# A change to a kernel

A Trainium2 kernel in raw Bass. Each change is traced through the code before it is run; then its result is given, and at the end why.

## The inputs

From the reference program:

~~~python
D_MODEL = 1024
BATCH = 1
SEQ = 256
DEPTH = 2
N_MIXERS = 4
ALPHA = (2 * DEPTH) ** 0.25
BETA = (8 * DEPTH) ** -0.25
LN_EPS = 1e-5
D_FF = 2816
FFN_HALF = 0.5
RET_HEADS = 4
RET_DK = D_MODEL // RET_HEADS
RET_DV = 2 * RET_DK
RET_CHUNK = 128
ROPE_BASE = 10000.0
RET_GN_EPS = 1e-5
S5_WIDTH = D_MODEL
S5_GROUP = 16
S5_GROUPS = S5_WIDTH // S5_GROUP
S5_STATE = 64
S5_CHUNK = 128
S5_DT_MIN = 1e-3
S5_DT_MAX = 1e-1
RW_HEAD = 64
RW_HEADS = D_MODEL // RW_HEAD
RW_DECAY_LORA = 64
RW_AAA_LORA = 64
RW_GATE_LORA = 128
RW_GN_EPS = 64e-5
RW_N_MIX = 6
LRU_WIDTH = D_MODEL
LRU_BLOCKS = 4
LRU_BLOCK = LRU_WIDTH // LRU_BLOCKS
CONV_WIDTH = 4
LRU_C = 8.0
LRU_A_MIN = 0.9
LRU_A_MAX = 0.999
kernel_name = 'hybrid_ret_s5_rwkv7_rglru_trunk'
~~~

The reference program's inputs, by name, type and shape:

~~~text
x: float32 [1, 256, 1024]
ln_g: float32 [2, 3, 1024]
ln_b: float32 [2, 3, 1024]
ffn_w1: float32 [2, 2, 1024, 2816]
ffn_w3: float32 [2, 2, 1024, 2816]
ffn_w2: float32 [2, 2, 2816, 1024]
ret_w_in: float32 [1, 1024, 6144]
ret_w_out: float32 [1, 2048, 1024]
s5_w_in: float32 [1, 1024, 1024]
s5_a_re: float32 [1, 64, 64]
s5_a_im: float32 [1, 64, 64]
s5_b_re: float32 [1, 64, 64, 16]
s5_b_im: float32 [1, 64, 64, 16]
s5_c_re: float32 [1, 64, 16, 64]
s5_c_im: float32 [1, 64, 16, 64]
s5_d: float32 [1, 1024]
s5_log_step: float32 [1, 64]
s5_w_glu: float32 [1, 1024, 1024]
s5_w_out: float32 [1, 1024, 1024]
rw_mu: float32 [0, 6, 1024]
rw_w_r: float32 [0, 1024, 1024]
rw_w_k: float32 [0, 1024, 1024]
rw_w_v: float32 [0, 1024, 1024]
rw_w0: float32 [0, 1024]
rw_w1: float32 [0, 1024, 64]
rw_w2: float32 [0, 64, 1024]
rw_a0: float32 [0, 1024]
rw_a1: float32 [0, 1024, 64]
rw_a2: float32 [0, 64, 1024]
rw_g1: float32 [0, 1024, 128]
rw_g2: float32 [0, 128, 1024]
rw_k_k: float32 [0, 1024]
rw_k_a: float32 [0, 1024]
rw_r_k: float32 [0, 16, 64]
rw_lnx_g: float32 [0, 1024]
rw_lnx_b: float32 [0, 1024]
rw_w_o: float32 [0, 1024, 1024]
lru_w_in: float32 [0, 1024, 2048]
lru_conv_w: float32 [0, 4, 1024]
lru_conv_b: float32 [0, 1024]
lru_w_a: float32 [0, 4, 256, 256]
lru_b_a: float32 [0, 1024]
lru_w_x: float32 [0, 4, 256, 256]
lru_b_x: float32 [0, 1024]
lru_lambda: float32 [0, 1024]
lru_w_out: float32 [0, 1024, 1024]
~~~

## The kernel

This version passes the check below. Parts that the changes do not touch are left out, as marked.

~~~python
from contextlib import ExitStack
import concourse.bass as bass
from concourse import mybir
ALU = mybir.AluOpType
ACT = mybir.ActivationFunctionType
F32 = mybir.dt.float32
F32R = mybir.dt.float32r
P = 128
D = 1024
T = 256
NT = T // P
KD = D // P
DFF = 2816
KF = DFF // P
BLK = 256
NB_FFN = DFF // BLK
HEADS, DK, DV = 4, 256, 512
NB_RET = (2 * HEADS * DK + 2 * HEADS * DV) // 512
ALPHA = 4.0 ** 0.25
LN_EPS = 1e-5
GN_EPS = 1e-5
CH = 2048
RING = 4
PAIRS = 32
NC = T // 2
NPOW = 7
# ... lines 27 to 33 stand in the diff
CHUNK_S5_IN, CHUNK_GLU, CHUNK_S5_OUT = 131, 135, 139
N_CHUNKS = 176
U_FFN = [0, 24, 35, 50]
U_RET, U_LAST_HEAD, U_S5_IN, U_GLU = 11, 23, 46, 48
_r = _z = 0
def _take(n, split):
    global _r, _z
    at = (_r, _z)
    _r += n
    if split:
        _z += n
    return at
# ... lines 46 to 69 left out
def build(nc, ins, out):
    ctx = ExitStack()
    with ctx:
        def sb(name, shape, dt=F32):
            return ctx.enter_context(nc.sbuf_tensor(name, shape, dt))
        def sem(name):
            return ctx.enter_context(nc.semaphore(name))
# ... lines 77 to 79 left out
        xt_hi = sb("xt_hi", [P, KD, T], F32R)
        xt_lo = sb("xt_lo", [P, KD, T], F32R)
# ... lines 82 to 88 left out
        unit = sb("unit", [P, 2, 4])
        stats = sb("stats", [P, NT, 20])
        s5_pow = sb("s5_pow", [P, 2, NPOW + 1, PAIRS])
        s5_abar = sb("s5_abar", [P, 3, PAIRS])
        s5_t = sb("s5_t", [P, KD, 16])
        s5_d = sb("s5_d", [P, KD])
# ... lines 95 to 120 left out
        ut = carve(4096, KD, T)
# ... lines 122 to 128 left out
        small = carve(0, 24, PAIRS)
        c_cmp = carve(768, 2, PAIRS, 16)
        b_in = carve(1792, 2, PAIRS, 16)
        bz = carve(2816, 4, PAIRS, 32)
        bprod = carve(6912, 2, PAIRS, 16)
        bbar = carve(7936, 2, PAIRS, 16)
        ca = carve(8960, 2, PAIRS, 16)
        bt_out = carve(9984, 2, 512)
        U = [ctx.enter_context(nc.psum_tensor(f"U{i}", [P, 512], F32)) for i in range(2)]
        TR = [ctx.enter_context(nc.psum_tensor(f"TR{i}", [P, 512], F32)) for i in range(2)]
        A = ctx.enter_context(nc.psum_tensor("A", [P, 2048], F32))
        bank = [A[:, 512 * i:512 * i + 512] for i in range(4)]
        acc = [A[:, 1024 * t:1024 * t + 1024] for t in range(2)]
        bt_dram = nc.dram_tensor("bt_dram", (KD, P, 4 * P), F32).ap()
        ca_dram = nc.dram_tensor("ca_dram", (P, 2, KD, 4 * 16), F32).ap()
        tab_dram = nc.dram_tensor("tab_dram", (KD, P, 2 * 4 * NC), F32).ap()
        raw_in = [sem(f"raw_in{i}") for i in range(RING)]
        w_hi, w_lo, out_used = sem("w_hi"), sem("w_lo"), sem("out_used")
        u_done = [sem(f"u_done{i}") for i in range(2)]
        u_free = [sem(f"u_free{i}") for i in range(2)]
        sil_done = [sem(f"sil_done{i}") for i in range(2)]
        t_done = sem("t_done")
        t_free = [sem(f"t_free{i}") for i in range(2)]
        t_hi = sem("t_hi")
        x_in = [sem(f"x_in{t}") for t in range(NT)]
        x_ready, x_scaled = sem("x_ready"), sem("x_scaled")
        gb_in, const_in = sem("gb_in"), sem("const_in")
        small_in, b_landed = sem("small_in"), sem("b_landed")
        ret_const_in = sem("ret_const_in")
        acc_done = sem("acc_done")
        out_done = sem("out_done")
        dve_chain, pool_chain = sem("dve_chain"), sem("pool_chain")
        rot_done, sc_done, sc_masked = sem("rot_done"), sem("sc_done"), sem("sc_masked")
# ... lines 162 to 167 stand in the diff
        tab_stored = [sem(f"tab_stored{i}") for i in range(2)]
        bt_in, tab_in, ct_in = ([sem(f"{k}_in{i}") for i in range(2)] for k in ("bt", "tab", "ct"))
        upad_ready, h_re, h_im = sem("upad_ready"), sem("h_re"), sem("h_im")
        zeroed, tm_ready, y_done, mask_in = sem("zeroed"), sem("tm_ready"), sem("y_done"), sem("mask_in")
        bu_done, bu_read = sem("bu_done"), sem("bu_read")
        g_re, g_im = sem("g_re"), sem("g_im")
        prod_done = [sem(f"prod_done{i}") for i in range(4)]
        y_in, act_gelu, act_hi, act_split = sem("y_in"), sem("act_gelu"), sem("act_hi"), sem("act_split")
        z_done, z_hi, z_split = sem("z_done"), sem("z_hi"), sem("z_split")
        def gt_part(gt, b, i):
            v = gt[:, 2 * b:2 * b + 2, :] if isinstance(i, int) else gt[:, bass.ds(4 * i + 2 * b, 2), :]
            return v.rearrange("p a n -> p (a n)")
# ... lines 180 to 185 left out
        def _(sp):
            def load(n, i=0, step=0):
                slot = n % RING
                if n >= RING:
                    sp.wait_ge(w_lo, n - RING + 1 + step * i)
                src = ins["wstream"][n] if step == 0 else \
                    ins["wstream"][bass.ds(n + step * i, 1), :, :].rearrange("a p n -> (a p) n")
                sp.dma_start(raw[:, slot, :], src).then_inc(raw_in[slot], 16)
            def loads(first, last):
                turns = (last - first) // RING
                with sp.Fori(0, turns) as i:
                    for k in range(RING):
# ... lines 198 to 209 stand in the diff
            sp.dma_start(c_cmp, ins["s5_c_compact"]).then_inc(b_landed, 16)
            sp.dma_start(s5_d[:, :], ins["s5_d"]).then_inc(b_landed, 16)
            loads(RING, 100)
            with sp.Fori(0, KD // 2) as i:
                for b in range(2):
                    for k in range(RING):
                        load(100 + RING * b + k, i, 2 * RING)
                    sp.wait_ge(tab_built, 2 * i + b + 1)
                    sp.dma_start(tab_dram[bass.ds(2 * i + b, 1), :, :].rearrange("a p n -> (a p) n"),
                                 tab[:, b].rearrange("p a n -> p (a n)")).then_inc(tab_stored[b], 16)
            def load_bt(kt):
                b = kt % 2
                if kt >= 2:
                    sp.wait_ge(bu_done, kt - 1)
                sp.dma_start(bt[:, b].rearrange("p a n -> p (a n)"), bt_dram[kt]).then_inc(bt_in[b], 16)
            def load_tab(kt):
                b = kt % 2
                if kt >= 2:
                    sp.wait_ge(g_im, kt - 1)
                    for m in (3, 2):
                        sp.wait_ge(prod_done[m], kt - 1)
                sp.dma_start(tab[:, b].rearrange("p a n -> p (a n)"), tab_dram[kt]).then_inc(tab_in[b], 16)
            def load_ct(kt):
                b = kt % 2
                if kt >= 2:
                    sp.wait_ge(y_done, kt - 1)
                sp.dma_start(ct[:, b, 0:2, :], ins["s5_c"][kt]).then_inc(ct_in[b], 16)
                for g in range(2):
                    half = slice(64 * g, 64 * g + 64)
                    for ri in range(2):
                        sp.dma_start(ct[half, b, 2 + ri, :].rearrange("p (i g n) -> p i g n", i=4, g=2)[:, :, g, :],
                                     ca_dram[half, ri, kt, :].rearrange("p (i n) -> p i n", i=4))\
                          .then_inc(ct_in[b], 16)
            for c in range(2):
                sp.wait_ge(tab_stored[c], 16 * KD // 2)
                sp.wait_ge(bt_out_free[c], 16 * KD // 2)
            sp.wait_ge(ca_stored, 16)
            sp.wait_ge(zeroed, 1)
            sp.dma_start(bd_mask, ins["bd_mask"]).then_inc(mask_in, 16)
# ... lines 249 to 255 left out
            for kt in range(2, KD):
                if kt + 1 < KD:
# ... lines 258 to 261 left out
            for t in range(NT):
                for h in range(2):
                    cols = slice(512 * h, 512 * h + 512)
                    sp.wait_ge(x_ready, 4 * 5 + 2 * t + h + 1)
                    sp.dma_start(out[P * t:P * t + P, cols], x[:, t, cols]).then_inc(out_done, 16)
            sp.wait_ge(out_done, 16 * 2 * NT)
        @block.tensor
        def _(pe):
# ... lines 270 to 277 left out
            def in_pair(n, u, i=0, du=0, between=None, l=None):
                for t in range(NT):
# ... lines 280 to 283 left out
                    for c in range(2):
# ... lines 285 to 288 left out
                        for k in range(4):
# ... lines 290 to 292 left out
                            last = product(U[t][:, :], xt_hi[:, kd, tok], xt_lo[:, kd, tok], b_hi, b_lo,
                                           kd == 0, kd == KD - 1)
                            if kd == KD - 1:
# ... lines 296 to 298 left out
            def out_chunks(ns, k0, k_last, between=None):
                for t in range(NT):
                    tok = slice(P * t, P * t + P)
                    for half in range(2):
                        for c, n in enumerate(ns):
# ... lines 304 to 343 left out
                                            sil[:, t, P * j:P * j + P], ident[:, :])
                last.then_inc(t_done, 1)
            def ffn(f, l, extra=None):
                n, u = CHUNK_FFN[f], U_FFN[f]
                in_pair(n, u, l=l)
                with pe.Fori(0, (NB_FFN - 1) // 2) as i:
                    for b in (1, 2):
                        in_pair(n + 2 * b, u + b, i, 2, between=lambda: transpose_g(f, b - 1, i))
                n += 2 * NB_FFN
                def gt_ready(b):
                    r = TR_FFN[f][0] + b
                    pe.wait_ge(t_free[r % 2], r // 2 + 1)
# ... lines 356 to 370 stand in the diff
                        last = pe.transpose(TR[r % 2][:, P * m:P * m + P],
# ... lines 372 to 377 stand in the diff
                for pair in range(PAIRS):
                    i, kt = pair % 4, pair // 4
                    for ri in range(2):
                        last = pe.matmul(TR[r % 2][32 * i:32 * i + 32, 16 * kt:16 * kt + 16],
                                         bz[:, 2 + ri, pair, :], c_cmp[:, ri, pair, :],
                                         start=ri == 0, stop=ri == 1)
                last.then_inc(t_done, 1)
            ffn(0, 0, extra=transpose_b)
            def transpose_qk(b, t):
                r = TR_QK[0] + 2 * b + t
                begin_tr(r)
# ... lines 389 to 451 left out
            ffn(1, 2)
            ffn(2, 3)
            def columns_pair(n, u, middle=None):
                for m in range(4):
# ... lines 456 to 460 left out
                    for c in range(2):
                        if m == 0:
                            pe.wait_ge(w_lo, n + c + 1)
                        for k in range(4):
# ... lines 465 to 467 left out
                            last = product(U[h][:, 256 * (m % 2):256 * (m % 2) + 256],
                                           w_hi_sb[:, at, cols], w_lo_sb[:, at, cols],
                                           xt_hi[:, kd, :], xt_lo[:, kd, :], kd == 0, kd == KD - 1)
# ... lines 471 to 489 left out
            def c_h(kt):
# ... lines 491 to 498 left out
                for ri, ready in enumerate((h_re, h_im)):
# ... lines 500 to 513 left out
            for kt in range(KD):
                c_h(kt)
                if kt + 3 < KD:
                    b_u(kt + 3)
            pe.wait_ge(act_split, KD)
            for b in range(2):
                columns_pair(CHUNK_GLU + 2 * b, U_GLU + b)
            for p in range(2):
                pe.wait_ge(z_split, 2 * (p + 1))
                out_chunks([CHUNK_S5_OUT + 2 * p, CHUNK_S5_OUT + 2 * p + 1], 4 * p, KD - 1)
            ffn(3, 5)
        @block.scalar
        def _(act):
            def prep(n, i=0, step=0, used=True):
                if n >= N_CHUNKS:
                    return
                slot = n % RING
                act.wait_ge(raw_in[slot], 16 * (n // RING + 1) + 4 * step * i)
                if not used:
                    act.wait_ge(out_used, n_out_used(n - RING))
                act.activation(w_hi_sb[:, slot, :], raw[:, slot, :], ACT.Copy).then_inc(w_hi, 1)
            def split_x(l, t):
                for h in range(2):
                    r = TR_X[l][0] + 2 * t + h
                    act.wait_ge(t_done, r + 1)
                    act.activation(xt_hi[:, 4 * h:4 * h + 4, P * t:P * t + P],
                                   TR[r % 2][:, :].rearrange("p (k n) -> p k n", k=4), ACT.Copy)\
                       .then_inc(t_hi, 1)
            def scale_x(l, t):
                act.activation(x[:, t, :], x[:, t, :], ACT.Copy, scale=ALPHA).then_inc(x_scaled, 1)
            def load_gb(norm):
                if norm > 0:
                    act.wait_ge(x_ready, 4 * norm)
                for j, name in enumerate(("ln_g", "ln_b")):
# ... lines 548 to 553 stand in the diff
                    prep(1)
                scale_x(l, 0)
                if l > 0:
                    prep(n + 2, used=False)
                split_x(l, 1)
                scale_x(l, 1)
                if l == 0:
                    prep(n + 2)
                prep(n + 3)
                if norm is not None:
                    load_gb(norm)
            def silu_half(u, t, i=0):
# ... lines 566 to 571 left out
            def ffn(f, l, norm, extra=None, late=None):
                n, u = CHUNK_FFN[f], U_FFN[f]
                open_stage(l, n, norm)
                if extra:
                    extra()
                silu_half(u, 0)
                with act.Fori(0, (NB_FFN - 1) // 2) as i:
                    for b in (1, 2):
                        silu_half(u + b - 1, 1, i)
                        prep(n + 2 * b + 2, i, 4)
                        prep(n + 2 * b + 3, i, 4)
                        split_g(f, b - 1, i)
                        silu_half(u + b, 0, i)
                n += 2 * NB_FFN
                silu_half(u + NB_FFN - 1, 1)
# ... lines 587 to 607 stand in the diff
                        act.wait_ge(bt_out_free[b], 16 * (kt // 2))
# ... lines 609 to 614 stand in the diff
                   .then_inc(t_free[r % 2], 1)
                act.wait_ge(p_ca, 2)
                act.dma_start(ca_dram.rearrange("p a k n -> p (a k n)"),
                              ca.rearrange("p a b n -> p (a b n)")).then_inc(ca_stored, 16)
            def ret_constants():
                for b in range(2):
                    act.wait_ge(bt_out_free[b], 16 * 4)
                act.wait_ge(ca_stored, 16)
                act.wait_ge(t_free[(TR_BT[0] + KD) % 2], (TR_BT[0] + KD) // 2 + 1)
                act.dma_start(cossin.rearrange("p a t n -> p (a t n)"), ins["cossin"]).then_inc(ret_const_in, 16)
                act.dma_start(masks.rearrange("p h a n -> p (h a n)"), ins["masks"]).then_inc(ret_const_in, 16)
            ffn(0, 0, 0, extra=s5_trig, late=store_bt)
# ... lines 627 to 676 left out
            for m in range(4, 10):
                prep(n + m, used=False)
            ffn(1, 2, 2)
            ffn(2, 3, 3)
# ... lines 681 to 689 left out
            prep(n + 2, used=False)
# ... lines 691 to 699 left out
            def pad_u(kt):
                if kt == 0:
                    act.wait_ge(u_free[0], U_S5_IN + 1)
                    act.wait_ge(zeroed, 1)
                else:
                    if kt == 2:
                        act.wait_ge(u_free[1], U_S5_IN + 2)
                    act.wait_ge(bu_done, kt)
                for i in range(4):
                    rows = slice(32 * i, 32 * i + 32)
                    last = act.activation(upad[rows, i, :], ut[rows, kt, :], ACT.Copy)
                last.then_inc(upad_ready, 1)
            take_u(0, 0)
            pad_u(0)
            take_u(0, 1)
            prep(n + 4)
            prep(n + 5)
# ... lines 717 to 722 stand in the diff
                act.wait_ge(y_in, kt + 1)
# ... lines 724 to 730 stand in the diff
                    pad_u(kt + 4)
                gelu_y(kt)
            act.wait_ge(h_im, KD)
            act.wait_ge(h_re, KD)
            load_gb(4)
            def sigmoid(b, h):
                act.wait_ge(u_done[h], n_u_done(U_GLU + b))
                if b >= 1:
                    act.wait_ge(z_done, h + 1)
                act.activation(rotin[:, h, :], U[h][:, :], ACT.Sigmoid).then_inc(u_free[h], 1)
            def split_z(b, h):
                act.wait_ge(z_done, 2 * b + h + 1)
# ... lines 743 to 754 left out
            for m in range(4, 6):
                prep(n + m, used=False)
            ffn(3, 5, 5)
        @block.vector
        def _(dve):
            chain = [0]
            n_var = [0]
            def link(ins_):
                chain[0] += 1
                ins_.then_inc(dve_chain, 1)
                dve.wait_ge(dve_chain, chain[0])
            def prep(n, i=0, step=0):
                if n >= N_CHUNKS:
                    return
                slot = n % RING
                dve.wait_ge(w_hi, n + 1 + step * i)
                dve.tensor_tensor(w_lo_sb[:, slot, :], raw[:, slot, :], w_hi_sb[:, slot, :].bitcast(F32),
                                  ALU.subtract).then_inc(w_lo, 1)
            def split(dst, hi, r, z, i=0):
                dve.wait_ge(t_hi, z + 1 + 2 * i)
                src = TR[r % 2][:, :]
                if len(dst.shape) == 3:
                    src = src.rearrange("p (k n) -> p k n", k=4)
                dve.tensor_tensor(dst, src, hi.bitcast(F32), ALU.subtract).then_inc(t_free[r % 2], 1)
# ... lines 779 to 783 left out
            def norm(k, t, factor):
# ... lines 785 to 787 left out
                for h, cols in enumerate(halves):
                    dve.wait_ge(acc_done, 4 * k + 2 * t + h + 1)
                    link(dve.scalar_tensor_tensor(out=x[:, t, cols], in0=acc[t][:, cols], scalar=factor,
                                                  in1=x[:, t, cols], op0=ALU.mult, op1=ALU.add))
                    last = dve.bn_stats(st[:, 6 * h:6 * h + 6], x[:, t, cols])
                link(last)
                link(dve.bn_aggr(st[:, 12:14], st[:, 0:12]))
                n_var[0] += 1
                dve.tensor_scalar(st[:, 14:15], st[:, 13:14], LN_EPS, None, ALU.add).then_inc(var_ready, 1)
                dve.wait_ge(gb_in, 32 * (k + 1))
                for h, cols in enumerate(halves):
                    link(dve.scalar_tensor_tensor(out=x[:, t, cols], in0=x[:, t, cols], scalar=st[:, 12:13],
                                                  in1=gb[:, 0, cols], op0=ALU.subtract, op1=ALU.mult))
                    if h == 0:
                        dve.wait_ge(rstd_ready, n_var[0])
                    dve.scalar_tensor_tensor(out=x[:, t, cols], in0=x[:, t, cols], scalar=st[:, 15:16],
                                             in1=gb[:, 1, cols], op0=ALU.mult, op1=ALU.add)\
                       .then_inc(x_ready, 1)
            def open_stage(l, n, factor):
                for t in range(NT):
                    if l > 0:
                        norm(l - 1, t, factor)
                    split_x(l, t)
                    if l == 0 and t == 0:
                        prep(0)
                        prep(1)
                prep(n + 2)
                prep(n + 3)
            def gate(u, t, i=0):
                dve.wait_ge(sil_done[t], n_sil(u) + 2 * i)
                dve.tensor_tensor(sil[:, t, :], sil[:, t, :], U[t][:, BLK:2 * BLK], ALU.mult)\
                   .then_inc(u_free[t], 1)
# ... lines 820 to 833 stand in the diff
                        prep(n + 2 * b + 2, i, 4)
                        prep(n + 2 * b + 3, i, 4)
                        split_g(f, b - 1, i)
                        gate(u + b, 0, i)
                n += 2 * NB_FFN
                gate(u + NB_FFN - 1, 1)
                prep(n + 2)
                prep(n + 3)
# ... lines 842 to 851 stand in the diff
                link(dve.tensor_scalar(small[:, 6, :], small[:, 5, :], 1.0 / TURN, ROUNDER, ALU.mult, ALU.add))
                link(dve.tensor_scalar(small[:, 7, :], small[:, 6, :], ROUNDER, None, ALU.subtract))
                src = small[:, 5, :]
                for j, part in enumerate(TURN_PARTS):
                    link(dve.scalar_tensor_tensor(out=small[:, 8 + j, :], in0=small[:, 7, :], scalar=-part,
                                                  in1=src, op0=ALU.mult, op1=ALU.add))
# ... lines 858 to 898 stand in the diff
                dve.wait_ge(u_done[t], n_u_done(U_RET + b))
                src = U[t][:, :].rearrange("p (h a n) -> p h a n", h=2, a=2)
                cos, sin = (cossin[:, j, t, :].unsqueeze(1).to_broadcast([P, 2, P]) for j in range(2))
                if b == 0 and t == 0:
                    dve.wait_ge(ret_const_in, 32)
                if b or t:
                    dve.wait_ge(rot_done, 2 * b + t)
                dve.tensor_tensor(rtmp[:, 0], src[:, :, 0], cos, ALU.mult)
                dve.tensor_tensor(rtmp[:, 1], src[:, :, 1], sin, ALU.mult)
                dve.tensor_tensor(rtmp[:, 2], src[:, :, 0], sin, ALU.mult)
                dve.tensor_tensor(rtmp[:, 3], src[:, :, 1], cos, ALU.mult).then_inc(u_free[t], 1)
# ... lines 910 to 912 left out
                dve.tensor_tensor(rot[:, :, 0, :], rtmp[:, 0], rtmp[:, 1], ALU.subtract)
                dve.tensor_tensor(rot[:, :, 1, :], rtmp[:, 2], rtmp[:, 3], ALU.add).then_inc(rot_done, 1)
# ... lines 915 to 922 left out
            def norm_head(h, t):
# ... lines 924 to 928 left out
                link(dve.bn_stats(st[:, 0:6], o))
                link(dve.bn_aggr(st[:, 12:14], st[:, 0:6]))
                n_var[0] += 1
                dve.tensor_scalar(st[:, 14:15], st[:, 13:14], GN_EPS, None, ALU.add).then_inc(var_ready, 1)
                dve.wait_ge(u_free[t], U_RET + 5 + 2 * h + 1)
                read = u_free[t] if h == HEADS - 1 else o_read
                dve.scalar_tensor_tensor(out=og[:, t, :], in0=o, scalar=st[:, 12:13], in1=g_sb[:, t, :],
                                         op0=ALU.subtract, op1=ALU.mult).then_inc(read, 1)
# ... lines 937 to 963 left out
                norm_head(HEADS - 1, t)
            split_head(HEADS - 1)
            for m in range(4, 10):
                prep(n + m)
            ffn(1, 2, 1.0)
            ffn(2, 3, 0.5)
            n = CHUNK_S5_IN
            for t in range(NT):
                norm(3, t, 0.5)
                for h in range(2):
                    r, z = (v + 2 * t + h for v in TR_X[4])
# ... lines 975 to 981 stand in the diff
                re, im = bank[2 * (kt % 2)], bank[2 * (kt % 2) + 1]
                dve.wait_ge(tab_in[kt % 2], 16 * (kt // 2 + 1))
                dve.wait_ge(bu_done, kt + 1)
                if kt >= 1:
                    dve.wait_ge(g_im, kt)
                for m, (a, w) in enumerate(((re, cos), (im, nsin), (im, cos), (re, nsin))):
                    last = tt(rotin[:, m, :], a, w, ALU.mult)
                last.then_inc(bu_read, 1)
            def recur(kt):
                dve.wait_ge(bu_read, kt + 1)
                tt(rotin[:, 0, :], rotin[:, 0, :], rotin[:, 1, :], ALU.subtract)
                link(tt(rotin[:, 2, :], rotin[:, 2, :], rotin[:, 3, :], ALU.add))
                for j, (done, used) in enumerate(((g_re, prod_done[3]), (g_im, prod_done[2]))):
                    if kt >= 1:
                        dve.wait_ge(used, kt)
                    for q in range(4):
                        pair, at = 4 * kt + q, slice(NC * q, NC * q + NC)
                        last = dve.tensor_tensor_scan(
                            gs[:, j, at], s5_abar[:, 2, pair:pair + 1].to_broadcast([P, NC]),
                            rotin[:, 2 * j, at], 0.0, ALU.mult, ALU.add)
                    last.then_inc(done, 1)
            def turn_out_re(kt):
# ... lines 1004 to 1006 left out
                tt(h_sb[:, 0, :, 1:NC + 1], *(prod[:, m, :].rearrange("p (q n) -> p q n", q=4) for m in (0, 1)),
                   ALU.add).then_inc(h_re, 1)
            def add_du(kt):
                dve.wait_ge(y_done, kt + 1)
                if kt >= 2:
                    dve.wait_ge(act_gelu, kt - 1)
                dve.scalar_tensor_tensor(out=sil[:, kt % 2, :], in0=ut[:, kt, :], scalar=s5_d[:, kt:kt + 1],
                                         in1=U[kt % 2][:, 0:256], op0=ALU.mult, op1=ALU.add)\
                   .then_inc(y_in, 1)
            def split_act(kt):
                dve.wait_ge(act_hi, kt + 1)
                tt(xt_lo[:, kt, :], ut[:, kt, :], xt_hi[:, kt, :].bitcast(F32), ALU.subtract)\
                    .then_inc(act_split, 1)
            for kt in range(KD):
                turn_in(kt)
# ... lines 1022 to 1027 stand in the diff
                    split_act(kt - 3)
            turn_out_re(KD - 1)
            for kt in (KD - 2, KD - 1):
                add_du(kt)
                split_act(kt - 1)
            split_act(KD - 1)
            n = CHUNK_GLU
            for b in range(2):
                for h in range(2):
                    k = 4 * b + 2 * h
                    dve.wait_ge(u_free[h], U_GLU + b + 1)
                    tt(gs[:, h, :], ut[:, k:k + 2, :].rearrange("p k n -> p (k n)"), rotin[:, h, :], ALU.mult)\
# ... lines 1040 to 1044 left out
                    tt(from_parity(gt_lo, k), gs[:, h, :].rearrange("p (k a c) -> p k a c", k=2, a=2),
                       from_parity(gt_hi, k).bitcast(F32), ALU.subtract)\
# ... lines 1047 to 1050 left out
            ffn(3, 5, 1.0)
# ... lines 1052 to 1054 left out
        def _(pool):
            def tt(out_, a, b, op):
                return pool.tensor_tensor(out_, a, b, op)
            chain = [0]
            def link(ins_):
                chain[0] += 1
                ins_.then_inc(pool_chain, 1)
                pool.wait_ge(pool_chain, chain[0])
            n_var = [0]
            def rsqrt(norms):
                for _ in range(norms):
                    for t in range(NT):
                        n_var[0] += 1
# ... lines 1068 to 1077 stand in the diff
                f_re, f_im = (v.unsqueeze(2).to_broadcast([P, PAIRS, 16]) for v in factor)
                for ri, other in enumerate((1, 0)):
                    tt(bprod[:, 0], f_re, a[:, ri], ALU.mult)
                    link(tt(bprod[:, 1], f_im, a[:, other], ALU.mult))
                    put(ri, bprod[:, 0], bprod[:, 1], ops[ri])
            def put_diagonal(ri, a, b, op):
                for g in range(2):
                    half = slice(64 * g, 64 * g + 64)
                    step = tt(bz[half, ri, :, 16 * g:16 * g + 16], a[half], b[half], op)
                link(step)
            abar = (s5_abar[:, 0, :], s5_abar[:, 1, :])
            times((small[:, 20, :], small[:, 21, :]), b_in,
                  lambda ri, a, b, op: link(tt(bbar[:, ri], a, b, op)))
            times(abar, bbar, put_diagonal)
            for ri in range(2):
# ... lines 1093 to 1100 stand in the diff
            tt(bprod[:, 0], abar[0].unsqueeze(2).to_broadcast([P, PAIRS, 16]), c_cmp[:, 0], ALU.mult)
            link(tt(bprod[:, 1], abar[1].unsqueeze(2).to_broadcast([P, PAIRS, 16]), c_cmp[:, 1], ALU.mult))
            link(tt(ca[:, 0], bprod[:, 0], bprod[:, 1], ALU.add))
            tt(bprod[:, 0], abar[1].unsqueeze(2).to_broadcast([P, PAIRS, 16]), c_cmp[:, 0], ALU.mult)
            link(tt(bprod[:, 1], abar[0].unsqueeze(2).to_broadcast([P, PAIRS, 16]), c_cmp[:, 1], ALU.mult))
            tt(ca[:, 1], bprod[:, 0], bprod[:, 1], ALU.subtract).then_inc(p_ca, 1)
            rsqrt(1 + HEADS + 1)
            pool.wait_ge(x_ready, 8)
            pool.memset(ct.rearrange("p a b n -> p (a b n)"), 0.0)
            pool.memset(upad.rearrange("p q n -> p (q n)"), 0.0)
            pool.memset(h_sb[:, :, :, 0:1], 0.0).then_inc(zeroed, 1)
            per_table = 3 * NPOW
            base = chain[0]
            def build_table(b, i):
                c, ns = (tab[:, b, j, :].rearrange("p (q t) -> p q t", q=4) for j in range(2))
# ... lines 1116 to 1118 left out
                one, zero = (unit[:, j, :].unsqueeze(2) for j in range(2))
                tt(c[:, :, 0:1], one, one, ALU.mult)
                tt(ns[:, :, 0:1], zero, one, ALU.mult).then_inc(pool_chain, 1)
                for k in range(NPOW):
                    m = 1 << k
                    pairs = slice(4 * b, 4 * b + 4) if isinstance(i, int) else bass.ds(8 * i + 4 * b, 4)
                    pc, pns = (s5_pow[:, j, k + 1, pairs].unsqueeze(2).to_broadcast([P, 4, m]) for j in range(2))
                    tmp = [rotin[:, j, 0:4 * m].rearrange("p (q t) -> p q t", q=4) for j in range(4)]
                    pool.wait_ge(pool_chain, at + 1 + 3 * k)
                    tt(tmp[0], c[:, :, 0:m], pc, ALU.mult)
                    tt(tmp[1], ns[:, :, 0:m], pns, ALU.mult)
                    tt(tmp[2], c[:, :, 0:m], pns, ALU.mult)
                    tt(tmp[3], ns[:, :, 0:m], pc, ALU.mult).then_inc(pool_chain, 1)
                    pool.wait_ge(pool_chain, at + 2 + 3 * k)
                    tt(c[:, :, m:2 * m], tmp[0], tmp[1], ALU.subtract).then_inc(pool_chain, 1)
                    tt(ns[:, :, m:2 * m], tmp[2], tmp[3], ALU.add)\
                        .then_inc(pool_chain if k < NPOW - 1 else tab_built, 1)
# ... lines 1136 to 1138 left out
            with pool.Fori(1, KD // 2) as i:
# ... lines 1140 to 1143 left out
            for kt in range(KD):
                cos, nsin = (tab[:, kt % 2, j, :] for j in range(2))
                for m, w, j in ((0, cos, 0), (3, nsin, 0), (1, nsin, 1), (2, cos, 1)):
# ... lines 1147 to 1153 left out
                tt(tm.rearrange("p (b n) -> p b n", b=8), s5_t[:, kt, :].unsqueeze(1).to_broadcast([P, 8, 16]),
# ... lines 1155 to 1157 left out
                tt(h_sb[:, 1, :, 1:NC + 1], *(prod[:, m, :].rearrange("p (q n) -> p q n", q=4) for m in (3, 2)),
                   ALU.subtract).then_inc(h_im, 1)
# ... lines 1160 to 1173 left out
def _lay_out(inp):
# ... lines 1175 to 1177 left out
    def ffn(i, j):
        parts.append(_chunks_in(_interleave(inp["ffn_w1"][i, j], inp["ffn_w3"][i, j], 256)))
        parts.append(_chunks_out(inp["ffn_w2"][i, j]))
    ffn(0, 0)
# ... lines 1182 to 1185 left out
    ffn(0, 1)
    ffn(1, 0)
# ... lines 1188 to 1190 left out
    ffn(1, 1)
# ... lines 1192 to 1194 left out
    step = np.broadcast_to(inp["s5_log_step"][0][:, None], (64, 64))
    a_par = np.stack([states(inp["s5_a_re"][0]), states(inp["s5_a_im"][0]), states(step)], axis=1)
# ... lines 1197 to 1199 left out
    for ri, name in enumerate(("s5_c_re", "s5_c_im")):
# ... lines 1201 to 1206 left out
    cossin = np.stack([np.cos(ang), np.sin(ang)]).astype(f)
# ... lines 1208 to 1215 left out
    return {
# ... lines 1217 to 1219 left out
        "s5_a": a_par, "s5_b": b_par, "s5_c": c.reshape(8, 128, 2, 128),
        "s5_d": inp["s5_d"][0].reshape(8, 128).T, "cossin": cossin, "masks": masks,
    }
def kernel(**inputs):
# ... lines 1224 to 1228 left out
    ins = {k: nc.dram_tensor(f"in_{k}", v.shape, F32, kind="ExternalInput").ap() for k, v in laid.items()}
    out = nc.dram_tensor("out", (T, D), F32, kind="ExternalOutput").ap()
    build(nc, ins, out)
    r = run_bass_kernel_spmd(nc, [{f"in_{k}": v for k, v in laid.items()}], core_ids=[0])
    return r.results[0]["out"].reshape(1, T, D)
~~~

## The check

Each version is built for the chip and then run in the instruction-level simulator with its race detector on. The run must end, and the outputs must be finite and agree with the reference within bounds. A version can fail by a data race, a semaphore race, a deadlock, NaN or inf, wrong values, a read of memory that it has not written, or a refusal by the build. The simulator fills memory that was never written with NaN and refuses most reads of bytes that still belong to an earlier tile.

## Change 1, to the kernel above

~~~diff
--- before.py
+++ after.py
@@ -27,7 +27,6 @@
 TURN = 6.283185307179586
 TURN_PARTS = (6.28125, 1015 / 2 ** 19, -6.516827184555041e-07)
 PI_DOWN = 3.1415925
-BZ_STEPS = 11
 ROUNDER = 12582912.0
 CHUNK_FFN = [0, 65, 98, 143]
 CHUNK_RET_IN, CHUNK_RET_OUT = 33, 57
@@ -162,6 +161,7 @@
         o_done, o_read, og_done = sem("o_done"), sem("o_read"), sem("og_done")
         var_ready, rstd_ready = sem("var_ready"), sem("rstd_ready")
         p_dt, p_theta, p_trig = sem("p_dt"), sem("p_theta"), sem("p_trig")
+        bz_ready = sem("bz_ready")
         p_f, p_ca, ca_stored = sem("p_f"), sem("p_ca"), sem("ca_stored")
         bt_out_free = [sem(f"bt_out_free{i}") for i in range(2)]
         tab_built = sem("tab_built")
@@ -198,12 +198,12 @@
                         load(first + k, i, RING)
                 for n in range(first + turns * RING, last):
                     load(n)
+            sp.dma_start(small[:, 0:3, :], ins["s5_a"]).then_inc(small_in, 16)
             sp.dma_start(x[:, 0, :], ins["x"][0:P, :]).then_inc(x_in[0], 16)
             sp.dma_start(ident[:, :], ins["ident"]).then_inc(const_in, 16)
             load(0)
             load(1)
             sp.dma_start(x[:, 1, :], ins["x"][P:T, :]).then_inc(x_in[1], 16)
-            sp.dma_start(small[:, 0:3, :], ins["s5_a"]).then_inc(small_in, 16)
             load(2)
             load(3)
             sp.dma_start(b_in, ins["s5_b"]).then_inc(b_landed, 16)
@@ -356,15 +356,18 @@
                 gt_ready(NB_FFN - 3)
                 gt_ready(NB_FFN - 2)
                 out_chunks([n], 0, KF - 1, between=lambda: transpose_g(f, NB_FFN - 1))
-                if extra:
-                    extra()
                 for p in range(5):
                     if p == 4:
                         gt_ready(NB_FFN - 1)
                     out_chunks([n + 1 + 2 * p, n + 2 + 2 * p], 2 + 4 * p, KF - 1)
-            def transpose_b():
-                pe.wait_ge(pool_chain, BZ_STEPS)
-                for kt in range(KD):
+                    if extra:
+                        extra(p)
+            def transpose_b(p):
+                if p == 0:
+                    pe.wait_ge(bz_ready, 1)
+                if p == 4:
+                    return
+                for kt in (2 * p, 2 * p + 1):
                     r = TR_BT[0] + kt
                     begin_tr(r)
                     for m in range(4):
@@ -372,6 +375,8 @@
                                             bz[:, m, 4 * kt:4 * kt + 4, :].rearrange("p a b -> p (a b)"),
                                             ident[:, :])
                     last.then_inc(t_done, 1)
+                if p < 3:
+                    return
                 r = TR_BT[0] + KD
                 begin_tr(r)
                 pe.wait_ge(p_ca, 1)
@@ -548,6 +553,8 @@
                     act.dma_start(gb[:, j, :], ins[name][norm:norm + 1, :].to_broadcast([P, D]))\
                        .then_inc(gb_in, 16)
             def open_stage(l, n, norm):
+                if l == 0:
+                    s5_exp_dt()
                 split_x(l, 0)
                 if l == 0:
                     prep(0)
@@ -587,21 +594,22 @@
                 prep(n + 2)
                 prep(n + 3)
                 split_g(f, NB_FFN - 1)
-                if late:
-                    late()
-                for m in range(4, 13):
-                    prep(n + m, used=False)
+                prep(n + 4, used=False)
+                for p in range(4):
+                    prep(n + 5 + 2 * p, used=False)
+                    prep(n + 6 + 2 * p, used=False)
+                    if late:
+                        late(p)
             def s5_exp_dt():
                 act.wait_ge(small_in, 16)
                 act.activation(small[:, 3, :], small[:, 2, :], ACT.Exp).then_inc(p_dt, 1)
             def s5_trig():
-                s5_exp_dt()
                 act.wait_ge(p_theta, 1)
                 act.activation(small[:, 11, :], small[:, 4, :], ACT.Exp)
                 act.activation(small[:, 12, :], small[:, 10, :], ACT.Sin)
                 act.activation(small[:, 13, :], small[:, 10, :], ACT.Sin, scale=0.5).then_inc(p_trig, 1)
-            def store_bt():
-                for kt in range(KD):
+            def store_bt(p):
+                for kt in (2 * p, 2 * p + 1):
                     r, b = TR_BT[0] + kt, kt % 2
                     act.wait_ge(t_done, r + 1)
                     if kt >= 2:
@@ -609,6 +617,8 @@
                     act.activation(bt_out[:, b, :], TR[r % 2][:, :], ACT.Copy).then_inc(t_free[r % 2], 1)
                     act.wait_ge(t_free[r % 2], r // 2 + 1)
                     act.dma_start(bt_dram[kt], bt_out[:, b, :]).then_inc(bt_out_free[b], 16)
+                if p < 3:
+                    return
                 r = TR_BT[0] + KD
                 act.wait_ge(t_done, r + 1)
                 act.activation(s5_t.rearrange("p k n -> p (k n)"), TR[r % 2][:, 0:16 * KD], ACT.Copy)\
@@ -717,6 +727,7 @@
             take_u(1, 0)
             pad_u(1)
             take_u(1, 1)
+            pad_u(2)
             prep(n + 6)
             prep(n + 7)
             def gelu_y(kt):
@@ -724,7 +735,6 @@
                 act.activation(ut[:, kt, :], sil[:, kt % 2, :], ACT.Gelu_apprx_tanh).then_inc(act_gelu, 1)
                 act.wait_ge(act_gelu, kt + 1)
                 act.activation(xt_hi[:, kt, :], ut[:, kt, :], ACT.Copy).then_inc(act_hi, 1)
-            pad_u(2)
             pad_u(3)
             for kt in range(KD):
                 if kt + 4 < KD:
@@ -820,14 +830,10 @@
             def split_g(f, b, i=0):
                 r, z = (v + b for v in TR_FFN[f])
                 split(gt_part(gt_lo, b, i), gt_part(gt_hi, b, i), r, z, i)
-            def ffn(f, l, factor, extra=None, late=None):
+            def ffn(f, l, factor):
                 n, u = CHUNK_FFN[f], U_FFN[f]
                 open_stage(l, n, factor)
-                if extra:
-                    extra()
                 gate(u, 0)
-                if late:
-                    late()
                 with dve.Fori(0, (NB_FFN - 1) // 2) as i:
                     for b in (1, 2):
                         gate(u + b - 1, 1, i)
@@ -842,10 +848,15 @@
                 split_g(f, NB_FFN - 1)
                 for m in range(4, 13):
                     prep(n + m)
-            are, aim, dt = small[:, 0, :], small[:, 1, :], small[:, 3, :]
             def tt(out_, a, b, op):
                 return dve.tensor_tensor(out_, a, b, op)
+            are, aim, dt = small[:, 0, :], small[:, 1, :], small[:, 3, :]
             def s5_theta():
+                dve.wait_ge(small_in, 16)
+                tt(small[:, 18, :], are, are, ALU.mult)
+                link(tt(small[:, 19, :], aim, aim, ALU.mult))
+                link(tt(small[:, 17, :], small[:, 18, :], small[:, 19, :], ALU.add))
+                link(dve.reciprocal(small[:, 17, :], small[:, 17, :]))
                 dve.wait_ge(p_dt, 1)
                 tt(small[:, 4, :], dt, are, ALU.mult)
                 link(tt(small[:, 5, :], dt, aim, ALU.mult))
@@ -858,41 +869,8 @@
                     src = small[:, 8 + j, :]
                 dve.tensor_scalar(small[:, 10, :], small[:, 10, :], -PI_DOWN, PI_DOWN, ALU.max, ALU.min)\
                    .then_inc(p_theta, 1)
-            def s5_factors():
-                s = lambda j: small[:, j, :]
-                dve.wait_ge(p_trig, 1)
-                mag, sin, sin_half = s(11), s(12), s(13)
-                cos, am1, den, t0, t1 = s(14), s(15), s(17), s(18), s(19)
-                ar, ai = s5_abar[:, 0, :], s5_abar[:, 1, :]
-                link(dve.scalar_tensor_tensor(out=t0, in0=sin_half, scalar=-2.0, in1=sin_half,
-                                              op0=ALU.mult, op1=ALU.mult))
-                link(dve.tensor_scalar(cos, t0, 1.0, None, ALU.add))
-                tt(ai, mag, sin, ALU.mult)
-                link(tt(ar, mag, cos, ALU.mult))
-                link(dve.tensor_scalar(am1, ar, 1.0, None, ALU.subtract))
-                tt(t0, are, are, ALU.mult)
-                link(tt(t1, aim, aim, ALU.mult))
-                link(tt(den, t0, t1, ALU.add))
-                link(dve.reciprocal(den, den))
-                tt(t0, am1, are, ALU.mult)
-                link(tt(t1, ai, aim, ALU.mult))
-                link(tt(t0, t0, t1, ALU.add))
-                link(tt(s(20), t0, den, ALU.mult))
-                tt(t0, ai, are, ALU.mult)
-                link(tt(t1, am1, aim, ALU.mult))
-                link(tt(t0, t0, t1, ALU.subtract))
-                link(tt(s(21), t0, den, ALU.mult))
-                dve.tensor_copy(s5_pow[:, 0, 0, :], cos)
-                link(dve.tensor_scalar(s5_pow[:, 1, 0, :], sin, -1.0, None, ALU.mult))
-                for k in range(1, NPOW + 1):
-                    c, ns = s5_pow[:, 0, k - 1, :], s5_pow[:, 1, k - 1, :]
-                    tt(t0, c, c, ALU.mult)
-                    tt(t1, ns, ns, ALU.mult)
-                    link(dve.scalar_tensor_tensor(out=s5_pow[:, 1, k, :], in0=c, scalar=2.0, in1=ns,
-                                                  op0=ALU.mult, op1=ALU.mult))
-                    link(tt(s5_pow[:, 0, k, :], t0, t1, ALU.subtract))
-                tt(s5_abar[:, 2, :], mag, mag, ALU.mult).then_inc(p_f, 1)
-            ffn(0, 0, 0.5, extra=s5_theta, late=s5_factors)
+            s5_theta()
+            ffn(0, 0, 0.5)
             def rotate(b, t):
                 if b >= 4:
                     return
@@ -975,7 +953,7 @@
                     dve.wait_ge(t_hi, z + 1)
                     tt(by_parity(xt_lo, h, t), TR[r % 2][:, :].rearrange("p (k c a) -> p k a c", k=4, a=2),
                        by_parity(xt_hi, h, t).bitcast(F32), ALU.subtract).then_inc(t_free[r % 2], 1)
-            for m in range(2, 8):
+            for m in range(2, 6):
                 prep(n + m)
             def turn_in(kt):
                 cos, nsin = (tab[:, kt % 2, j, :] for j in range(2))
@@ -1022,6 +1000,9 @@
                 if kt >= 1:
                     turn_out_re(kt - 1)
                 recur(kt)
+                if kt == 0:
+                    prep(n + 6)
+                    prep(n + 7)
                 if kt >= 2:
                     add_du(kt - 2)
                 if kt >= 3:
@@ -1068,10 +1049,41 @@
                         pool.wait_ge(var_ready, n_var[0])
                         tt(stats[:, t, 15:16], stats[:, t, 14:15], minus_half[:, :], ALU.pow)\
                             .then_inc(rstd_ready, 1)
+            are, aim = small[:, 0, :], small[:, 1, :]
+            def s5_factors():
+                s = lambda j: small[:, j, :]
+                pool.wait_ge(p_trig, 1)
+                mag, sin, sin_half = s(11), s(12), s(13)
+                cos, am1, den, t0, t1 = s(14), s(15), s(17), s(18), s(19)
+                ar, ai = s5_abar[:, 0, :], s5_abar[:, 1, :]
+                link(tt(t0, sin_half, sin_half, ALU.mult))
+                link(pool.tensor_scalar(cos, t0, -2.0, 1.0, ALU.mult, ALU.add))
+                tt(ai, mag, sin, ALU.mult)
+                link(tt(ar, mag, cos, ALU.mult))
+                link(pool.tensor_scalar(am1, ar, 1.0, None, ALU.subtract))
+                tt(t0, am1, are, ALU.mult)
+                link(tt(t1, ai, aim, ALU.mult))
+                link(tt(t0, t0, t1, ALU.add))
+                link(tt(s(20), t0, den, ALU.mult))
+                tt(t0, ai, are, ALU.mult)
+                link(tt(t1, am1, aim, ALU.mult))
+                link(tt(t0, t0, t1, ALU.subtract))
+                link(tt(s(21), t0, den, ALU.mult))
+                pool.tensor_copy(s5_pow[:, 0, 0, :], cos)
+                link(pool.tensor_scalar(s5_pow[:, 1, 0, :], sin, -1.0, None, ALU.mult))
+                for k in range(1, NPOW + 1):
+                    c, ns = s5_pow[:, 0, k - 1, :], s5_pow[:, 1, k - 1, :]
+                    tt(t0, c, c, ALU.mult)
+                    tt(t1, ns, ns, ALU.mult)
+                    link(tt(s(22), c, ns, ALU.mult))
+                    tt(s5_pow[:, 0, k, :], t0, t1, ALU.subtract)
+                    link(tt(s5_pow[:, 1, k, :], s(22), s(22), ALU.add))
+                tt(s5_abar[:, 2, :], mag, mag, ALU.mult).then_inc(p_f, 1)
             pool.memset(minus_half[:, :], -0.5)
             pool.memset(unit[:, 0, :], 1.0)
             link(pool.memset(unit[:, 1, :], 0.0))
             link(pool.memset(bz.rearrange("p a b c -> p (a b c)"), 0.0))
+            s5_factors()
             pool.wait_ge(p_f, 1)
             pool.wait_ge(b_landed, 48)
             def times(factor, a, put, ops=(ALU.subtract, ALU.add)):
@@ -1093,8 +1105,8 @@
                 for g in range(2):
                     half = slice(64 * g, 64 * g + 64)
                     step = pool.tensor_copy(bz[half, 2 + ri, :, 16 * g:16 * g + 16], bbar[half, ri])
-            link(step)
-            assert chain[0] == BZ_STEPS
+            step.then_inc(bz_ready, 1)
+            pool.wait_ge(bz_ready, 1)
             zeros = unit[:, 1, 0:1].unsqueeze(2).to_broadcast([P, PAIRS, 16])
             tt(c_cmp[:, 1], zeros, c_cmp[:, 1], ALU.subtract).then_inc(p_ca, 1)
             pool.wait_ge(p_ca, 1)
~~~

### Trace

1. The hunks, in order.
 - Constants: `BZ_STEPS` goes; semaphore `bz_ready` is added.
 - SP: the `small[:, 0:3, :]` load moves to the front.
 - PE: `extra` runs after each of five `out_chunks` calls; `transpose_b(p)` does two TR rounds per call, plus the C round at p = 3.
 - ACT: `s5_exp_dt` moves into `open_stage`; `late(p)` is spread among the preps; `pad_u(2)` goes ahead of `prep(n + 6)`.
 - DVE: `s5_theta` runs before `ffn(0, …)` and now makes rows 17 to 19; `s5_factors` leaves; preps n+6 and n+7 move behind `recur(0)`.
 - Pool: gains `s5_factors` using row 22; the last bz copy signals `bz_ready`.

2. Is the start free of a cycle? DVE now begins with `dve.wait_ge(small_in, 16)`, then `dve.wait_ge(p_dt, 1)`. ACT reaches `s5_exp_dt()` before its first `split_x`, and that waits only for `small_in`, raised by SP's front DMA. `s5_exp_dt` is defined before `ffn(0, …)` is called on ACT, so the name resolves. DVE raises `p_theta` before its `open_stage`; ACT needs it only in `s5_trig`. No edge runs back.

3. Rows of `small`: `carve(0, 24, PAIRS)` has rows 0 to 23, so row 22 is inside. DVE writes 18, then 19 under `link`, then 17 under `link`, then the reciprocal of 17 under `link`. Each dependent read therefore follows a completion wait. Pool reads `den` (17) after `p_trig`, which ACT raises after `p_theta`, which DVE raises after those links. Pool's overwrites of 18 and 19 have the same order behind DVE's reads.

4. Pool `s5_factors`, by hand. `t0 = sin_half²` is linked; `cos = -2*t0 + 1` is linked; `ai`, then `ar` linked; `am1` linked; `t0`, then `t1` linked; the sum, row 20, the second pair, its difference and row 21 are all linked. The algebra matches the removed DVE code.
 Doubling, k = 1: reads slot 0, where `cos` is copied and `-sin` is linked. It makes t0, t1, s(22) (linked), then `pow[0,1] = t0 - t1` and linked `pow[1,1] = 2*c*ns`. k = 4 has the same shape; k = 7 writes slot 7 of `NPOW + 1 = 8`.
 The unlinked instruction before each linked one covers the same 128 partitions. The Trainium skill's GPSIMD page says each core starts N+1 only after its share of N, and an instruction completes when all eight cores are done. A wait on the later one therefore covers the earlier one here.
 All operands are SBUF, so Pool's lack of PSUM access is not involved. `tensor_scalar` with two immediates has the shape DVE used; nothing printed forbids it on Pool.

5. Who else read what DVE used to make? `s5_abar[:, 2]` is read by DVE in `recur`. Is it now a race? Pool writes it with `p_f` and waits on `p_f`; later it raises `tab_built`. SP waits for that before storing the table and waits for `tab_stored` before `load_tab`; DVE waits for `tab_in` in `turn_in(0)`, before `recur(0)`. The chain is closed.
 Later retention buffers in the same carve area: ACT's `ret_constants` waits for `ca_stored`, which follows `p_ca` ≥ 2, after all of Pool's use of `small`. DVE waits for `ret_const_in` before its first `rtmp` write.

6. `bz_ready`. The put-diagonal steps are linked; four copies follow on halves 0–63 and 64–127, with only the last signalling. Could copies on the low half be pending? The copies on cores 0–3 precede the last one, on cores 4–7; idle cores still answer for each instruction, so all-core completion passes through the earlier ones in each core's order. The removed `link(step)` relied on the same span.
 Pool chain numbers: 25 links come with `s5_factors` (11 plus 7*2) and one goes. `base = chain[0]` is taken afterwards, so table waits shift together; the only fixed count was PE's `BZ_STEPS`, now replaced.

7. FFN output interleave, n = 22 for the first FFN. ACT preps n+4, then (n+5, n+6), (n+7, n+8), (n+9, n+10), (n+11, n+12): nine, equal to `range(4, 13)`.
 p = 0: PE uses n+1 and n+2, then issues BT rounds 0 and 1. ACT's n+5 and n+6 need n+1 and n+2 used, which came before those rounds; then `late(0)` drains rounds 0 and 1.
 p = 1: PE uses n+3 and n+4 (n+4 is prepped already) and issues rounds 2 and 3, which need the drains of 0 and 1; these wait on nothing later.
 p = 2: PE needs n+5 and n+6, prepped before `late(0)`.
 p = 3: PE needs n+7 and n+8, prepped before `late(1)`, then issues rounds 6 and 7 and the C round. ACT's n+11 and n+12 need n+7 and n+8 used, before those rounds.
 p = 4: PE uses n+9 and n+10; `transpose_b(4)` returns.
 Each wait points to earlier work.

8. TR ring and accumulators. The order of rounds is still last g, BT 0 to 7, C. `gt_ready(NB_FFN - 1)` at p = 4 finds an already passed value. Transposes land in TR banks while the open sums sit in `A`, so the `first_mm` clearing per bank cannot touch them. `bt_out_free` waits keep their values: kt = 2 waits 16, kt = 7 waits 48.

9. Pool against PE at p = 3: PE waits `p_ca` ≥ 1, which Pool reaches without PE, and `rsqrt` comes after both `p_ca` increments. ACT's `p_ca` ≥ 2 is equally free of a return edge.

10. S5 input stage, n = 131. ACT's `pad_u(2)` waits for `bu_done` ≥ 2, so for B rounds 0 and 1; `pad_u(0)` and `pad_u(1)` precede it, and `u_free[1]` was raised after `take_u(1, 1)`. Chunks 137 and 138 are GLU chunks (135–138), used after the kt loop. DVE runs `turn_in(0)` and `recur(0)`, then waits for `w_hi` of 137; ACT delivers after `pad_u(2)`. If B round 1 needs `bu_read`, DVE raised it in `turn_in(0)`.
 Does SP issue load 141, which waits for chunk 137's `w_lo`, ahead of the tables that `turn_in(0)` needs? Those lines (249 to 255) are left out. What is printed shows no such order.
 Slot reuse: chunk 137 takes slot 1 after 133, whose use both `take_u(1, ·)` calls have waited for. DVE preps keep chunk order: 133 to 136, then 137 and 138.

11. Weighing. No fault is found in the printed lines. The riskiest access is Pool reading rows made by DVE and ACT, closed by `pool.wait_ge(p_trig, 1)`. The delayed preps 137 and 138 leave the main residual doubt, a deadlock through unseen SP order. The forecast is that the version passes.

Verdict before the run: it passes the check (chance of passing: 80 in 100).

### Result

The version passed the check.

## Why change 1 passed

A near version was refused by the build:

~~~text
ValueError: I-6451: Engine Pool is invalid for TensorScalarPtr instruction. Must be DVE. A scalar_tensor_tensor runs only on the Vector engine (DVE), and the compiler refuses the program. Use nc.vector.scalar_tensor_tensor
  line 1242, in kernel: build(nc, ins, out)
  line 1015, in build: @block.gpsimd
  line 1084, in _: s5_theta()
  line 1041, in s5_theta: link(pool.scalar_tensor_tensor(out=small[:, 8 + j, :], in0=small[:, 7, :], scalar=-part,
~~~

From that version to this one (the hunks that bear on the fault; 4 others are left out):

~~~diff
--- before.py
+++ after.py
@@ -851,4 +851,24 @@
             def tt(out_, a, b, op):
                 return dve.tensor_tensor(out_, a, b, op)
+            are, aim, dt = small[:, 0, :], small[:, 1, :], small[:, 3, :]
+            def s5_theta():
+                dve.wait_ge(small_in, 16)
+                tt(small[:, 18, :], are, are, ALU.mult)
+                link(tt(small[:, 19, :], aim, aim, ALU.mult))
+                link(tt(small[:, 17, :], small[:, 18, :], small[:, 19, :], ALU.add))
+                link(dve.reciprocal(small[:, 17, :], small[:, 17, :]))
+                dve.wait_ge(p_dt, 1)
+                tt(small[:, 4, :], dt, are, ALU.mult)
+                link(tt(small[:, 5, :], dt, aim, ALU.mult))
+                link(dve.tensor_scalar(small[:, 6, :], small[:, 5, :], 1.0 / TURN, ROUNDER, ALU.mult, ALU.add))
+                link(dve.tensor_scalar(small[:, 7, :], small[:, 6, :], ROUNDER, None, ALU.subtract))
+                src = small[:, 5, :]
+                for j, part in enumerate(TURN_PARTS):
+                    link(dve.scalar_tensor_tensor(out=small[:, 8 + j, :], in0=small[:, 7, :], scalar=-part,
+                                                  in1=src, op0=ALU.mult, op1=ALU.add))
+                    src = small[:, 8 + j, :]
+                dve.tensor_scalar(small[:, 10, :], small[:, 10, :], -PI_DOWN, PI_DOWN, ALU.max, ALU.min)\
+                   .then_inc(p_theta, 1)
+            s5_theta()
             ffn(0, 0, 0.5)
             def rotate(b, t):
@@ -1030,18 +1050,5 @@
                         tt(stats[:, t, 15:16], stats[:, t, 14:15], minus_half[:, :], ALU.pow)\
                             .then_inc(rstd_ready, 1)
-            are, aim, dt = small[:, 0, :], small[:, 1, :], small[:, 3, :]
-            def s5_theta():
-                pool.wait_ge(p_dt, 1)
-                tt(small[:, 4, :], dt, are, ALU.mult)
-                link(tt(small[:, 5, :], dt, aim, ALU.mult))
-                link(pool.tensor_scalar(small[:, 6, :], small[:, 5, :], 1.0 / TURN, ROUNDER, ALU.mult, ALU.add))
-                link(pool.tensor_scalar(small[:, 7, :], small[:, 6, :], ROUNDER, None, ALU.subtract))
-                src = small[:, 5, :]
-                for j, part in enumerate(TURN_PARTS):
-                    link(pool.scalar_tensor_tensor(out=small[:, 8 + j, :], in0=small[:, 7, :], scalar=-part,
-                                                  in1=src, op0=ALU.mult, op1=ALU.add))
-                    src = small[:, 8 + j, :]
-                pool.tensor_scalar(small[:, 10, :], small[:, 10, :], -PI_DOWN, PI_DOWN, ALU.max, ALU.min)\
-                   .then_inc(p_theta, 1)
+            are, aim = small[:, 0, :], small[:, 1, :]
             def s5_factors():
                 s = lambda j: small[:, j, :]
@@ -1050,14 +1057,9 @@
                 cos, am1, den, t0, t1 = s(14), s(15), s(17), s(18), s(19)
                 ar, ai = s5_abar[:, 0, :], s5_abar[:, 1, :]
-                link(pool.scalar_tensor_tensor(out=t0, in0=sin_half, scalar=-2.0, in1=sin_half,
-                                              op0=ALU.mult, op1=ALU.mult))
-                link(pool.tensor_scalar(cos, t0, 1.0, None, ALU.add))
+                link(tt(t0, sin_half, sin_half, ALU.mult))
+                link(pool.tensor_scalar(cos, t0, -2.0, 1.0, ALU.mult, ALU.add))
                 tt(ai, mag, sin, ALU.mult)
                 link(tt(ar, mag, cos, ALU.mult))
                 link(pool.tensor_scalar(am1, ar, 1.0, None, ALU.subtract))
-                tt(t0, are, are, ALU.mult)
-                link(tt(t1, aim, aim, ALU.mult))
-                link(tt(den, t0, t1, ALU.add))
-                link(tt(den, unit[:, 0, 0:1].to_broadcast([P, PAIRS]), den, ALU.divide))
                 tt(t0, am1, are, ALU.mult)
                 link(tt(t1, ai, aim, ALU.mult))
@@ -1074,7 +1076,7 @@
                     tt(t0, c, c, ALU.mult)
                     tt(t1, ns, ns, ALU.mult)
-                    link(pool.scalar_tensor_tensor(out=s5_pow[:, 1, k, :], in0=c, scalar=2.0, in1=ns,
-                                                  op0=ALU.mult, op1=ALU.mult))
-                    link(tt(s5_pow[:, 0, k, :], t0, t1, ALU.subtract))
+                    link(tt(s(22), c, ns, ALU.mult))
+                    tt(s5_pow[:, 0, k, :], t0, t1, ALU.subtract)
+                    link(tt(s5_pow[:, 1, k, :], s(22), s(22), ALU.add))
                 tt(s5_abar[:, 2, :], mag, mag, ALU.mult).then_inc(p_f, 1)
             pool.memset(minus_half[:, :], -0.5)
@@ -1082,5 +1084,4 @@
             link(pool.memset(unit[:, 1, :], 0.0))
             link(pool.memset(bz.rearrange("p a b c -> p (a b c)"), 0.0))
-            s5_theta()
             s5_factors()
             pool.wait_ge(p_f, 1)
~~~

The move of the S5 set-up off DVE could most easily break on an instruction that Pool does not have. The deciding rule comes from the message: "A scalar_tensor_tensor runs only on the Vector engine (DVE)".

The near version put `s5_theta` on Pool, and the build stopped in its loop over `TURN_PARTS`, at `link(pool.scalar_tensor_tensor(out=small[:, 8 + j, :], …`. Its Pool `s5_factors` held two more such calls, one for `t0` and one for `s5_pow[:, 1, k, :]`. The build never reached them (not run).

This version keeps `s5_theta` on DVE, as `dve.scalar_tensor_tensor`, and only `s5_factors` goes to Pool. There `link(tt(t0, sin_half, sin_half, ALU.mult))` with `pool.tensor_scalar(cos, t0, -2.0, 1.0, ALU.mult, ALU.add)` makes the cosine. The doubling uses row 22: `link(tt(s(22), c, ns, ALU.mult))`, then the sum of that row with itself.

The split needs a crossing between engines: DVE makes `den` in row 17 under `link`, raises `p_theta`, ACT waits for it and raises `p_trig`, and Pool's `s5_factors` begins with `pool.wait_ge(p_trig, 1)`.

In the kernel before the change all these calls stood on DVE, which protected them.

On a chip. No chip run of this version is shown, and a pass in the simulator leaves that open.

The trace in hindsight. The forecast was right. Step 4 carried it: it walked the Pool rewrite and matched its algebra, and step 6's count of 25 links (11 plus 14) holds. It did not see that avoiding `scalar_tensor_tensor` on Pool kept the build from the refusal printed above.

Step 6 is false in "on cores 4–7": Pool cores are counted from the operand's start partition, so the 64-partition copies starting at 0 and at 64 both run on cores 0–3. The signal on the last copy still covers the earlier ones. Step 9 is too strong in "which Pool reaches without PE": Pool waits for `p_trig`, which ACT raises in `s5_trig` after `open_stage`, where `split_x` waits for PE's `t_done`; that PE work comes earlier in PE's order, so there is still no return edge.

The run settles the build's acceptance of `tensor_scalar` on Pool, and the doubt about load order in step 10. Step 10 rested on left-out lines for SP's order and for `take_u`; step 5 rested on left-out layout for the carve area.

To carry over. When arithmetic moves from DVE to Pool, check each instruction form for the new engine: `scalar_tensor_tensor` is refused there, while the `tensor_tensor` and two-immediate `tensor_scalar` forms used here were accepted. Then check that a semaphore chain orders the rows left on the old engine before the new engine reads them.
